# A change to a kernel

A Trainium2 kernel in raw Bass. Each change is traced through the code before it is run; then its result is given, and at the end why.

## The inputs

From the reference program:

~~~python
D_MODEL = 1024
BATCH = 1
SEQ = 512
DEPTH = 1
GRID_W = 64
CTX_LEN = 256
NA_HEADS = 8
NA_HEAD_DIM = 64
NA_WIDTH = NA_HEADS * NA_HEAD_DIM
NA_KH = 8
NA_KW = 16
NA_QB_W = 16
NA_KB_W = NA_QB_W + NA_KW
NA_NCB = GRID_W // NA_QB_W
HG_HEADS = 4
HG_DK = 128
HG_WIDTH = HG_HEADS * HG_DK
HG_CHUNK = 64
MIX_WIDTH = NA_WIDTH + HG_WIDTH
IN_COLS = 3 * NA_WIDTH + 5 * HG_WIDTH
PEER_HEADS = 8
PEER_NKEYS = 128
PEER_EXPERTS = PEER_NKEYS * PEER_NKEYS
PEER_TOPK = 16
PEER_DQ = 256
PEER_BLOCK = 128
N_MOD = 6
EPS = 1e-6
DEPTH_2 = 2
N_MEM = 256
HEAD_DIM = 64
N_MEM_HEADS = 4
MEM_WIDTH = N_MEM_HEADS * HEAD_DIM
CONV_WIDTH = D_MODEL - MEM_WIDTH
CONV_K = 3
N_Q_HEADS = CONV_WIDTH // HEAD_DIM
N_KV_HEADS = 4
GROUP = N_Q_HEADS // N_KV_HEADS
Q_WIDTH = N_Q_HEADS * HEAD_DIM
KV_WIDTH = N_KV_HEADS * HEAD_DIM
A_PROJ = 3 * CONV_WIDTH + MEM_WIDTH
B_PROJ = Q_WIDTH + MEM_WIDTH
WINDOW = 128
BLOCK = 128
REL_BUCKETS = 32
REL_MAX_DIST = 128
N_A = DEPTH_2 // 2
N_B = DEPTH_2 - N_A
def setup_inputs(seed=0):
    out = dict(first_inputs(seed))
    for name, value in second_inputs(seed + 1).items():
        if name != "x":
            out[name + "_2"] = value
    return out
def setup_inputs(seed=0):
    import zlib
    import numpy as np
    out = dict(_drawn_inputs(seed))
    spreads = {}
    factors = {'b_mod': 3.397,
     'norm1': 3.205,
     'na_rpb': 8.0,
     'hg_lb': 3.259,
     'hg_norm': 4.134,
     'kv_norm_2': 6.553,
     'b_sinks_2': 8.0,
     'mem_norm_2': 8.0}
    for name, (base, spread) in spreads.items():
        noise = np.random.default_rng([zlib.crc32(name.encode()), seed]).standard_normal(out[name].shape)
        drawn = base * np.exp(spread * noise) if base else spread * noise
        out[name] = jnp.asarray(drawn.astype(out[name].dtype))
    for name, factor in factors.items():
        out[name] = (out[name] * factor).astype(out[name].dtype)
    return out
~~~

## The kernel

This version passes the check below. Parts that the changes do not touch are left out, as marked.

~~~python
from contextlib import ExitStack
import numpy as np
import concourse.bass as bass
from concourse import mybir
from concourse.alu_op_type import AluOpType as ALU
ACT = mybir.ActivationFunctionType
AX = mybir.AxisListType
F32 = mybir.dt.float32
F32R = mybir.dt.float32r
U32 = mybir.dt.uint32
ds = bass.ds
P = 128
D, T, L, MEM = 1024, 512, 256, 256
KC = D // P
TT, LT = T // P, L // P
# ... lines 16 to 44 left out
        self.engine, self.sem, self.done, self.turn = engine, sem, 0, 0
# ... lines 46 to 50 left out
        self.before, self.per, self.turn, self.done = self.done, per, i * per + self.done, 0
# ... lines 52 to 54 left out
def program(nc, io, out):
# ... lines 56 to 60 left out
    ps = whole.enter_context(nc.psum_tensor("ps", [P, 8, 512], F32))
# ... lines 62 to 87 left out
    def project(pe, u, it, bank, rhs, pieces=1):
# ... lines 89 to 114 left out
    def split_hi(act, parts, u, t, pieces=1):
        weights_in(act, u, t, pieces)
        act.wait_ge(mm_done[u], turns[u] + t)
        act.activation(parts[0][:, u, :, :], wslot[:, u, :, :], ACT.Copy).then_inc(hi_ready[u], 1)
# ... lines 119 to 121 left out
    def rhs_hi(act, parts, src):
        for k in range(KC):
            act.activation(parts[2][:, k, :], src[:, k, :], ACT.Copy).then_inc(rhs_hi_ready, 1)
# ... lines 125 to 128 left out
    def product(pe, parts, u, t, bank, hi, lo, n=KC, chunk_in=None):
# ... lines 130 to 239 left out
    def att_pe(pe, a, i, before, fresh=lambda u: None, between=lambda u: None):
# ... lines 241 to 282 left out
    def att_act(act, a, i, after=lambda v: None):
# ... lines 284 to 290 left out
        def turned_probs(u):
# ... lines 292 to 294 left out
            act.activation(a.pT[:, u % 2, 0:n], turn_bank(a, u)[:, 0:n], ACT.Copy).then_inc(att_pT_ready, 1)
# ... lines 296 to 313 left out
    with ctx_mem:
        ctxT = sb("ctxT", [P, KC, L], on=ctx_mem)
        rstds = sb("rstds", [P, T + L + MEM], on=ctx_mem)
        na_stack = ctx_mem.enter_context(ExitStack())
        na_bias = sb("na_bias", [P, NA_H, 16, GRID_W], on=na_stack)
        with ExitStack() as local:
# ... lines 320 to 344 left out
            sum_bank = [ps[:, 4, :], ps[:, 5, 0:L], ps[:, 6, 0:MEM]]
            mod_bank = [ps[0:2, u, 0:2 * P] for u in range(MS)]
            ends = [KC, KC + KC // 2, 2 * KC]
            rstd_of = [rstds[:, 0:T], rstds[:, T:T + L], rstds[:, T + L:]]
# ... lines 349 to 351 left out
            with nc.Block() as block:
# ... lines 353 to 385 left out
                def _(pe):
# ... lines 387 to 413 left out
                    for g, (t0, k) in enumerate(groups):
# ... lines 415 to 417 left out
                        else:
                            for b in range(2):
                                mm = pe.matmul(sum_bank[1 if t0 == TT else 2], ones[:, :], sq[:, g % SQ, b * L:(b + 1) * L],
# ... lines 421 to 435 left out
                def _(act):
# ... lines 437 to 446 left out
                    with act.Fori(0, 6 * KC // 2 // MS) as i:
                        for u in range(MS):
                            projected(act, u, i)
                            act.activation(mod_rows[:, ds(i * (MS * 2 * P) + u * 2 * P, 2 * P)], mod_bank[u], ACT.Copy).then_inc(evacuated[u], 1)
# ... lines 451 to 487 left out
        with nc.Block() as block:
            @block.vector
            def _(dve):
                for dst, src, N, a, r in ((hT, xT, T, 0, rstds[:, 0:T]), (ctxT, ctxT, L, 1, rstds[:, T:T + L])):
# ... lines 492 to 500 left out
        with ExitStack() as local:
            qT = sb("na_q", [P, 2, T], on=local)
            kT = sb("na_k", [P, 2, T + L], on=local)
            v = sb("na_v", [P, 2, TT + LT, P], on=local)
            bias = sb("na_bias_now", [P, 2, 2, 16 * GRID_W], on=local)
            zeros = sb("na_zeros", [P, L], on=local)
            colmask = sb("na_colmask", [P, GRID_W], on=local)
            staged, k_done, pair_out, mask_in, na_v = sem("na_staged"), sem("na_k_done"), sem("na_pair_out"), sem("na_mask_in"), sem("na_chain")
            units = []
            for par in range(2):
                for h in range(2):
                    for t in range(TT):
                        off = (NA_KH - 1 - 2 * t) * GRID_W
                        hp = slice(64 * h, 64 * h + 64)
                        units.append(dict(q=qT[hp, par, t * P:(t + 1) * P], k=[(kT[hp, par, 0:T], T), (kT[hp, par, T:T + L], L)], sink=None,
# ... lines 516 to 521 left out
            STAGED = 5
            with nc.Block() as block:
# ... lines 524 to 530 left out
                def _(pe):
                    def project_rows(r, u):
                        pe.wait_ge(staged, STAGED * r + (u + STAGED))
                        weights_in(pe, u, r)
                        for k in range(KC):
                            mm = pe.matmul(ps[:, 7, :], wslot[:, u, k, :], hT[:, k, :], start=k == 0, stop=k == KC - 1)
                        mm.then_inc(mm_done[0] if u == 0 else k_done, 1)
                    def project_ctx(r):
                        pe.wait_ge(staged, STAGED * r + (2 + STAGED))
                        weights_in(pe, 2, r)
                        for c in range(LT):
                            for k in range(KC):
                                pe.matmul(ps[:, 7, L + c * P:L + (c + 1) * P], ctxT[:, k, c * P:(c + 1) * P], wslot[:, 2, k, :], start=k == 0, stop=k == KC - 1)
                        for k in range(KC):
                            mm = pe.matmul(ps[:, 7, 0:L], wslot[:, 1, k, :], ctxT[:, k, :], start=k == 0, stop=k == KC - 1)
                        mm.then_inc(mm_done[1], 1)
                    def project_v(r):
                        pe.wait_ge(staged, STAGED * r + (4 + STAGED))
                        for t in range(TT):
                            for k in range(KC):
                                mm = pe.matmul(ps[:, 7, t * P:(t + 1) * P], hT[:, k, t * P:(t + 1) * P], wslot[:, 2, k, :], start=k == 0, stop=k == KC - 1)
                        mm.then_inc(mm_done[2], 1)
                    def turn(i, more):
# ... lines 554 to 556 left out
                        def fresh(u):
                            if u % U == 0:
                                pe.wait_ge(staged, STAGED * 2 * i + STAGED * (u // U + 2))
                        def between(u):
                            r, step = 2 * i + (u // U + 1), u % U
                            if u < U or (more and u < 2 * U):
                                if step == 1:
                                    project_rows(r, 0)
                                elif step == 2:
                                    project_rows(r, 1)
                                elif step == 4:
                                    project_ctx(r)
                                elif step == 6:
                                    project_v(r)
                        att_pe(pe, a, i, accumulator_free, fresh, between)
                    pe.sem_inc(staged, STAGED)
                    pe.sem_inc(pair_out, 1)
                    project_rows(0, 0)
                    project_rows(0, 1)
                    project_ctx(0)
                    project_v(0)
# ... lines 578 to 581 left out
                def _(act):
                    def stage_q(r, par):
                        act.wait_ge(mm_done[0], turns[0] + r + 1)
                        act.activation(qT[:, par, :], ps[:, 7, :], ACT.Copy, scale=DH ** -0.5).then_inc(staged, 1)
                    def stage_k(r, par):
                        act.wait_ge(k_done, r + 1)
                        act.activation(kT[:, par, 0:T], ps[:, 7, :], ACT.Copy).then_inc(staged, 1)
                    def stage_ctx(r, par):
                        act.wait_ge(mm_done[1], turns[1] + r + 1)
                        act.activation(kT[:, par, T:T + L], ps[:, 7, 0:L], ACT.Copy).then_inc(staged, 1)
                        act.activation(v[:, par, TT:TT + LT, :].rearrange("p t n -> p (t n)"), ps[:, 7, L:2 * L], ACT.Copy).then_inc(staged, 1)
                    def stage_v(r, par):
                        act.wait_ge(mm_done[2], turns[2] + r + 1)
                        act.activation(v[:, par, 0:TT, :].rearrange("p t n -> p (t n)"), ps[:, 7, :], ACT.Copy).then_inc(staged, 1)
                    def turn(i, more):
                        def pair_done(par):
                            act.wait_ge(att_weighted, a.at(i) + U * (par + 1))
                            act.activation(yT[:, ds(2 * i + par, 1), :].rearrange("p a t -> p (a t)"), ps[:, 6, :], ACT.Copy).then_inc(pair_out, 1)
                        def after(u):
# ... lines 601 to 603 left out
                            if u < U or more:
# ... lines 605 to 622 left out
                def _(dve):
# ... lines 624 to 628 left out
                    def turn(i, more):
                        def between(u):
                            if u % U == 2 and (u < U or more):
# ... lines 632 to 637 left out
                        link.loop(i, att_links(a) + 2)
                        turn(i, True)
                    link.end(TURNS - 1)
                    turn(TURNS - 1, False)
            end_ring(3, PAIRS)
            a.end(TURNS)
        na_stack.close()
        with ExitStack() as local:
            pairs = sb("hg_pairs", [P, 2, LEVELS + 1, CH], on=local)
            go = sb("hg_go", [P, 2, T], on=local)
            q = sb("hg_q", [P, T], on=local)
            gate = sb("hg_gate", [P, T], on=local)
            v = sb("hg_v", [P, TT + LT, P], on=local)
            f = sb("hg_f", [P, 2, T + L], on=local)
            key = sb("hg_key", [P, 2, T + L], on=local)
            b = sb("hg_b", [P, 2, T + L], on=local)
            cut = sb("hg_cut", [P, LEVELS, T], on=local)
            kd = sb("hg_kd", [P, T + L], on=local)
            eb = sb("hg_eb", [P, 2, T], on=local)
            qe = sb("hg_qe", [P, 2, T], on=local)
            kdT = sb("hg_kdT", [P, TT + LT, P], on=local)
            masked = sb("hg_masked", [P, 2, LEVELS + 1, CH], on=local)
            at_ = sb("hg_at", [P, 2, NCH, CH], on=local)
            state = sb("hg_state", [P, 2, NCH, P], on=local)
            cur = sb("hg_cur", [P, 5], on=local)
            sq = sb("hg_sq", [P, T], on=local)
            next_q = sb("hg_next_q", [P, T], on=local)
            next_f = sb("hg_next_f", [P, 2, T + L], on=local)
            next_v = sb("hg_next_v", [P, TT + LT, P], on=local)
            next_g = sb("hg_next_g", [P, T], on=local)
            consts_in, hg_v, lb_ready = sem("hg_consts_in"), sem("hg_chain"), sem("hg_lb_ready")
            HG_LINKS = 1 + 1 + 1 + 2 * (1 + (NCH - 2) + NCH) + 2
            staged, v_copied, gates, logs, args, exps, cuts = sem("hg_staged"), sem("hg_v_copied"), sem("hg_gates"), sem("hg_logs"), sem("hg_args"), sem("hg_exps"), sem("hg_cuts")
            multiplied, masked_ready, kd_ready, turned, kdT_ready, states_summed = (sem("hg_multiplied"), sem("hg_masked_ready"), sem("hg_kd_ready"),
                                                                           sem("hg_turned"), sem("hg_kdT_ready"), sem("hg_states_summed"))
            states_ready, read_out, squared, summed, meaned, rooted, head_done = (sem("hg_states_ready"), sem("hg_read_out"), sem("hg_squared"), sem("hg_summed"),
                                                                       sem("hg_meaned"), sem("hg_rooted"), sem("hg_head_done"))
            COL0 = 3 * NA_H * DH
            HW = HG_H * DK
            order = [list(range(NCH)), list(range(NCH))[::-1]]
            last_of = [lambda c: c * CH + CH - 1, lambda c: c * CH]
            def halves(x, n, d):
                half = CH >> (n + 1)
                y = x.rearrange("p (b e j) -> p b e j", e=2, j=half)
                lo, hi = y[:, :, 0, :], y[:, :, 1, :]
                return (hi, lo, lo[:, :, half - 1:half]) if d == 0 else (lo, hi, hi[:, :, 0:1])
            with nc.Block() as block:
                @block.sync
                def _(sp):
                    sp.dma_start(pairs[:, :, :, :].rearrange("p a l t -> p (a l t)"), io["const_pairs"]).then_inc(consts_in, 16)
                    sp.dma_start(go[:, :, :].rearrange("p a t -> p (a t)"), io["const_go"]).then_inc(consts_in, 16)
                    with sp.Fori(0, HG_H) as i:
                        for u in (0, 1, 3, 4, 2):
                            load_weights(sp, u, i, (wslot[:, u, :, :], weights(io["w_in"], i * DK + (COL0 + u * HW))))
                STAGED = 8
                @block.tensor
                def _(pe):
                    def project_rows(r, u, bank, ctx):
                        weights_in(pe, u, r)
                        for k in range(KC):
                            mm = pe.matmul(bank, wslot[:, u, k, :], hT[:, k, :], start=k == 0, stop=k == KC - 1)
                        if ctx is not None:
                            for k in range(KC):
                                mm = pe.matmul(ctx, wslot[:, u, k, :], ctxT[:, k, :], start=k == 0, stop=k == KC - 1)
                        mm.then_inc(mm_done[u], 1)
                    def project_v(r, tiles):
                        for t in tiles:
                            if t == 0:
                                weights_in(pe, 3, r)
                            src, c = (hT, t) if t < TT else (ctxT, t - TT)
                            bank = ps[:, 7, t * P:(t + 1) * P] if t < TT else ps[:, 5, L + c * P:L + (c + 1) * P]
                            for k in range(KC):
                                mm = pe.matmul(bank, src[:, k, c * P:(c + 1) * P], wslot[:, 3, k, :], start=k == 0, stop=k == KC - 1)
                            if t == TT + LT - 1:
                                mm.then_inc(mm_done[3], 1)
                    def project_q_forward(r):
                        project_rows(r, 0, ps[:, 0, :], None)
                        project_rows(r, 1, ps[:, 1, :], ps[:, 3, 0:L])
                    def project_g(r):
                        pe.wait_ge(staged, STAGED * r + 5)
# ... lines 718 to 724 stand in the diff
                        pe.wait_ge(head_done, i + 1)
                        for d in range(2):
                            pe.wait_ge(kd_ready, 2 * i + d + 1)
                            if d:
                                pe.wait_ge(kdT_ready, 4 * i + 2)
# ... lines 730 to 735 stand in the diff
                            for c in order[d][:-1]:
                                pe.matmul(ps[:, 6, c * P:(c + 1) * P], kdT[:, c, :], v[:, c, :], start=True, stop=True)
                            c = order[d][-1]
# ... lines 739 to 748 stand in the diff
                            for c in range(NCH):
# ... lines 750 to 755 stand in the diff
                                mm.then_inc(multiplied, 1)
                                if more and d == 0:
                                    project_v(i + 1, [c + 2])
                            if more and d == 0:
# ... lines 760 to 767 stand in the diff
                                mm = pe.matmul(ps[:, 7, c * CH:(c + 1) * CH], state[:, d, c, :], qe[:, d, c * CH:(c + 1) * CH], start=False, stop=d == 1)
                        mm.then_inc(read_out, 1)
                        pe.wait_ge(squared, i + 1)
                        pe.matmul(ps[:, 6, :], ones[:, :], sq[:, :], start=True, stop=True).then_inc(summed, 1)
                    pe.sem_inc(head_done, 1)
                    pe.sem_inc(masked_ready, 1)
                    pe.sem_inc(read_out, 1)
                    project_q_forward(0)
                    project_v(0, range(TT + LT))
                    project_g(0)
                    project_backward(0)
                    with pe.Fori(0, HG_H - 1) as i:
                        head(i, True)
                    head(HG_H - 1, False)
                @block.scalar
                def _(act):
                    def stage_rows(r, u, dst, src, ctx_dst=None):
# ... lines 785 to 791 stand in the diff
                        stage_rows(r, 1, next_f[:, 0, 0:T], ps[:, 1, :], next_f[:, 0, T:])
                    def stage_v(r):
                        stage_rows(r, 3, next_v[:, 0:TT, :].rearrange("p t n -> p (t n)"), ps[:, 7, :],
                                   next_v[:, TT:, :].rearrange("p t n -> p (t n)"))
                    def stage_g(r):
                        stage_rows(r, 4, next_g[:, :], ps[:, 7, :])
                    def stage_backward(r):
                        stage_rows(r, 2, next_f[:, 1, 0:T], ps[:, 7, :], next_f[:, 1, T:])
                    def decays(i, d):
                        act.wait_ge(args, 4 * i + 2 * d + 1)
                        act.activation(kd[:, :], kd[:, :], ACT.Exp).then_inc(exps, 1)
                        act.activation(eb[:, d, :], b[:, d, 0:T], ACT.Exp).then_inc(exps, 1)
                    def cut_decays(i, d):
                        act.wait_ge(args, 4 * i + 2 * d + 2)
                        act.activation(cut[:, :, :], cut[:, :, :], ACT.Exp).then_inc(exps, 1)
                    def turned_keys(i, d):
                        act.wait_ge(turned, 2 * i + d + 1)
                        if d:
                            act.wait_ge(states_summed, 2 * i + 1)
                        act.activation(kdT[:, 0:TT, :].rearrange("p t n -> p (t n)"), ps[:, 4, :], ACT.Copy).then_inc(kdT_ready, 1)
                        act.activation(kdT[:, TT:, :].rearrange("p t n -> p (t n)"), ps[:, 5, 0:LT * P], ACT.Copy).then_inc(kdT_ready, 1)
                    def head(i, more):
                        act.wait_ge(staged, STAGED * i + STAGED)
                        act.activation(q[:, :], next_q[:, :], ACT.Silu)
                        act.activation(f[:, :, :], next_f[:, :, :], ACT.Sigmoid).then_inc(gates, 1)
                        act.wait_ge(head_done, i + 1)
                        act.activation(gate[:, :], next_g[:, :], ACT.Silu)
                        act.wait_ge(gates, 2 * i + 2)
                        act.activation(f[:, :, :], f[:, :, :], ACT.Ln).then_inc(logs, 1)
                        decays(i, 0)
                        if more:
                            stage_q(i + 1)
                        cut_decays(i, 0)
                        if more:
                            stage_forward(i + 1)
                        turned_keys(i, 0)
                        if more:
                            act.wait_ge(v_copied, i + 1)
                            stage_v(i + 1)
                        decays(i, 1)
                        if more:
                            stage_g(i + 1)
                        cut_decays(i, 1)
                        turned_keys(i, 1)
                        if more:
                            stage_backward(i + 1)
                        act.wait_ge(read_out, i + 2)
                        act.activation(sq[:, :], ps[:, 7, :], ACT.Square).then_inc(squared, 1)
                        act.wait_ge(meaned, i + 1)
                        act.activation(rstd[:, :], rstd[:, :], ACT.Sqrt).then_inc(rooted, 1)
                    act.activation(lb[:, 0, :, :], lb[:, 0, :, :], ACT.Sigmoid).then_inc(lb_ready, 1)
                    stage_q(0)
                    stage_forward(0)
                    stage_v(0)
                    stage_g(0)
                    stage_backward(0)
                    with act.Fori(0, HG_H - 1) as i:
                        head(i, True)
                    head(HG_H - 1, False)
                @block.vector
                def _(dve):
                    link = Chain(dve, hg_v)
                    dve.wait_ge(lb_ready, 1)
                    link(dve.tensor_scalar(lb[:, 1, :, :], lb[:, 0, :, :], -1.0, 1.0, ALU.mult, ALU.add))
                    lbs = lb[:, :, :, :].rearrange("p e d h -> p (e d) h")
                    dve.wait_ge(consts_in, 32)
                    def head(i):
                        dve.tensor_copy(cur[:, 0:4], lbs[:, :, ds(i, 1)].rearrange("p a h -> p (a h)"))
                        link(dve.tensor_copy(cur[:, 4:5], vA[:, ds(i + ROWS_A["hg_norm"], 1)]))
                        dve.wait_ge(read_out, i + 1)
                        dve.wait_ge(staged, STAGED * i + 5)
                        dve.tensor_copy(v[:, :, :], next_v[:, :, :]).then_inc(v_copied, 1)
                        dve.wait_ge(gates, 2 * i + 1)
                        for d in range(2):
                            last = dve.tensor_scalar(f[:, d, :], f[:, d, :], cur[:, 2 + d:3 + d], cur[:, d:d + 1], ALU.mult, ALU.add)
                        link(last)
                        dve.tensor_scalar(key[:, :, :], f[:, :, :], -1.0, 1.0, ALU.mult, ALU.add).then_inc(gates, 1)
                        dve.wait_ge(logs, i + 1)
                        for d in range(2):
                            go_ctx = go[:, 1, 0:1].broadcast_to([P, L])
                            flip = (lambda x: x) if d == 0 else (lambda x: x[:, ::-1])
                            dve.tensor_tensor_scan(flip(b[:, d, 0:T]), flip(go[:, d, :]), flip(f[:, d, 0:T]), 0.0, ALU.mult, ALU.add)
                            last = dve.tensor_tensor_scan(flip(b[:, d, T:T + L]), go_ctx, flip(f[:, d, T:T + L]), 0.0, ALU.mult, ALU.add)
                        link(last)
                        for d in range(2):
                            b4 = b[:, d, 0:T].rearrange("p (c j) -> p c j", j=CH)
                            end = b4[:, :, CH - 1:CH] if d == 0 else b4[:, :, 0:1]
                            ctx_end = b[:, d, T + L - 1:T + L] if d == 0 else b[:, d, T:T + 1]
# ... lines 880 to 882 left out
                            dve.tensor_tensor(kd[:, T:T + L], ctx_end.broadcast_to([P, L]), b[:, d, T:T + L], ALU.subtract).then_inc(args, 1)
# ... lines 884 to 915 left out
                            for c in range(NCH):
# ... lines 917 to 920 left out
                                dve.tensor_reduce(at_[:, d, c, :], masked[:, n % 2, :, :].rearrange("p l t -> p t l"), AX.X, ALU.add).then_inc(masked_ready, 1)
# ... lines 922 to 978 left out
    with ExitStack() as local:
# ... lines 980 to 1008 left out
        with nc.Block() as block:
# ... lines 1010 to 1018 left out
            def _(act):
                for t in range(TT):
                    act.wait_ge(h_turned, t + 1)
                    act.activation(htok[:, t, :], ps[:, 2 * (t % 2):2 * (t % 2) + 2, :].rearrange("p b n -> p (b n)"), ACT.Copy).then_inc(h_left, 1)
# ... lines 1023 to 1037 left out
        with nc.Block() as block:
# ... lines 1039 to 1104 left out
            def _(act):
                def route(r):
                    for side in range(2):
                        act.wait_ge(mm_done[side], turns[side] + r + 1)
                        act.activation(qT[:, side, :], ps[:, 4 + side, :], ACT.Copy).then_inc(q_ready, 1)
                    act.wait_ge(keys_turned, r + 1)
                    act.activation(keysT[:, :, :].rearrange("p s n -> p (s n)"), ps[:, 6, 0:2 * P], ACT.Copy).then_inc(q_ready, 1)
                    act.wait_ge(scored, r + 1)
                    act.wait_ge(top_done, r)
                    for side in range(2):
                        act.activation(s[:, side, :, :].rearrange("p t n -> p (t n)"), ps[:, 6 + side, :], ACT.Copy).then_inc(s_ready, 1)
# ... lines 1116 to 1121 left out
                def diags(h, t):
                    act.wait_ge(wgt_done, h * TT + t + 1)
                    for k in range(TOPK):
                        n = t * TOPK + k
                        act.wait_ge(v_used, h * PER + (n + 1 + CREDIT - DIAGS))
                        act.activation(diag[:, k % DIAGS, :], ident[:, :], ACT.Copy, scale=wgt[:, n:n + 1]).then_inc(diag_done, 1)
# ... lines 1128 to 1260 left out
    def memory_attention(name, layer, w_q, q0):
        PAIRS = 2
        with ExitStack() as local:
# ... lines 1264 to 1273 left out
            with nc.Block() as block:
# ... lines 1275 to 1297 left out
                def _(act):
                    with act.Fori(0, PAIRS) as i:
                        act.wait_ge(att_weighted, a.at(i))
                        projected(act, 0, i)
                        act.activation(qT[:, :], ps[:, 0, :], ACT.Copy, scale=DH ** -0.5).then_inc(evac, 1)
                        att_act(act, a, i)
                        act.wait_ge(att_weighted, a.at(i) + a.n)
                        act.activation(yT[:, i + CONV // P, :], ps[:, 6, :], ACT.Copy).then_inc(pair_out, 1)
# ... lines 1306 to 1320 left out
    def feed_forward(name, layer):
# ... lines 1322 to 1328 left out
        with ExitStack() as local:
# ... lines 1330 to 1336 left out
            with nc.Block() as block:
# ... lines 1338 to 1362 left out
                def _(act):
# ... lines 1364 to 1366 left out
                    for kind, f0, n, b, count in stages:
                        def turn(i, last):
                            t = i + b
                            if kind == "in":
                                for m in range(per):
# ... lines 1372 to 1375 left out
                                    act.activation(hid_hi[:, ds(i * per + m, 1), :].rearrange("p a t -> p (a t)"), hidden[:, m, :],
                                                   ACT.Copy).then_inc(hid_hi_ready, 1)
# ... lines 1378 to 1419 left out
    with ExitStack() as local:
# ... lines 1421 to 1427 left out
        with nc.Block() as block:
# ... lines 1429 to 1441 left out
            def _(act):
# ... lines 1443 to 1445 left out
                def turn(i, last):
                    act.wait_ge(evacuated[1], left[1] + i)
                    projected(act, 0, i)
                    act.activation(uu[:, :], ps[:, 0, :], ACT.Copy).then_inc(evacuated[0], 1)
# ... lines 1450 to 1488 left out
    with ExitStack() as local:
# ... lines 1490 to 1512 left out
        with nc.Block() as block:
# ... lines 1514 to 1545 left out
            def _(act):
                with act.Fori(0, HALVES) as i:
                    act.wait_ge(att_weighted, a.at(i))
                    for j in range(GROUP):
                        projected(act, j, i)
                        act.activation(qT[:, j, :], ps[:, j, :], ACT.Copy, scale=DH ** -0.5).then_inc(evac, 1)
                    def tile_done(j):
                        act.wait_ge(att_weighted, a.at(i) + PERJ * (j + 1))
                        act.activation(yT[:, i * GROUP + j, :], ps[:, 6 + j % 2, :], ACT.Copy).then_inc(tile_out, 1)
# ... lines 1555 to 1632 left out
def layout(inputs):
    a = {k: np.ascontiguousarray(np.asarray(v)) for k, v in inputs.items()}
    rows = lambda x: x.reshape(-1, P)
    out = {
        "x": a["x"].reshape(T, D), "ctx": a["ctx"].reshape(L, D), "mem": a["mem_2"].reshape(MEM, D),
# ... lines 1638 to 1662 left out
~~~

## The check

Each version is built for the chip and then run in the instruction-level simulator with its race detector on. The run must end, and the outputs must be finite and agree with the reference within bounds. A version can fail by a data race, a semaphore race, a deadlock, NaN or inf, wrong values, a read of memory that it has not written, or a refusal by the build. The simulator fills memory that was never written with NaN and refuses most reads of bytes that still belong to an earlier tile. The race detector takes semaphore waits and drains, with what follows from them, as order. Queue order serves between TensorE's matmuls and transposes, except in the row-tile case below; on another engine it does not order a compute instruction's write after an earlier compute instruction's read, whatever the distance. It also counts as data races, when nothing orders them, two engines on one PSUM bank and 32-partition quadrant, reads included; two matmuls from different row tiles of one tiling mode into one bank and quadrant; and two Pool instructions in which different Q7 cores both read or both write the same 16 partitions, the cores being counted from each operand's start partition. A wait on an engine's compute instruction covers its earlier compute instructions. Most reads of SBUF or PSUM bytes last written under another tensor's name are refused, padding included.

## Change 1, to the kernel above

~~~diff
--- before.py
+++ after.py
@@ -718,7 +718,7 @@
                         project_rows(r, 4, ps[:, 7, :], None)
                     def project_backward(r):
                         pe.wait_ge(staged, STAGED * r + 6)
-                        project_rows(r, 2, ps[:, 7, :], ps[:, 5, L:2 * L])
+                        project_rows(r, 2, ps[:, 7, :], ps[:, 3, 0:L])
                     def head(i, more):
                         if more:
                             project_q_forward(i + 1)
@@ -730,6 +730,11 @@
                             for t in range(TT + LT):
                                 mm = pe.transpose(ps[:, 4 + t // 4, t % 4 * P:(t % 4 + 1) * P], kd[:, t * P:(t + 1) * P], ident[:, :])
                             mm.then_inc(turned, 1)
+                            if more and d == 0:
+                                project_v(i + 1, [0, 1])
+                            if more and d == 1:
+                                pe.wait_ge(masked_ready, 8 * i + 5)
+                                project_backward(i + 1)
                             pe.wait_ge(kdT_ready, 4 * i + 2 * d + 2)
                             if d:
                                 pe.wait_ge(states_ready, 2 * i + 1)
@@ -739,10 +744,6 @@
                             for t in range(LT):
                                 mm = pe.matmul(ps[:, 6, c * P:(c + 1) * P], kdT[:, TT + t, :], v[:, TT + t, :], start=t == 0, stop=t == LT - 1)
                             mm.then_inc(states_summed, 1)
-                            if more and d == 0:
-                                project_v(i + 1, [0, 1])
-                            if more and d == 1:
-                                project_backward(i + 1)
                             pe.wait_ge(cuts, 2 * i + d + 1)
                             if more and d == 0:
                                 pe.wait_ge(staged, STAGED * (i + 1) + 3)
@@ -750,6 +751,8 @@
                                 n = NCH * d + c
                                 tok_ = slice(c * CH, (c + 1) * CH)
                                 pe.wait_ge(masked_ready, 8 * i + max(n - 1, 0) + 1)
+                                if more and d == 1 and c == 1:
+                                    pe.wait_ge(staged, STAGED * (i + 1) + STAGED)
                                 for l in range(LEVELS + 1):
                                     lhs, rhs = (cut[:, l, tok_], cut[:, l, tok_]) if l < LEVELS else (key[:, d, tok_], q[:, tok_])
                                     mm = pe.matmul(ps[:, 2 * (n % 2) + l // 4, (l % 4) * P:(l % 4 + 1) * P], lhs, rhs, start=True, stop=True)
@@ -760,8 +763,6 @@
                                 project_g(i + 1)
                         pe.wait_ge(masked_ready, 8 * i + 9)
                         pe.wait_ge(states_ready, 2 * i + 2)
-                        if more:
-                            pe.wait_ge(staged, STAGED * (i + 1) + STAGED)
                         for c in range(NCH):
                             for d in range(2):
                                 pe.matmul(ps[:, 7, c * CH:(c + 1) * CH], v[:, c, :], at_[:, d, c, :], start=d == 0, stop=False)
@@ -785,7 +786,7 @@
                         act.wait_ge(mm_done[u], turns[u] + r + 1)
                         act.activation(dst, src, ACT.Copy).then_inc(staged, 1)
                         if ctx_dst is not None:
-                            act.activation(ctx_dst, ps[:, 3, 0:L] if u == 1 else ps[:, 5, L:2 * L], ACT.Copy).then_inc(staged, 1)
+                            act.activation(ctx_dst, ps[:, 5, L:2 * L] if u == 3 else ps[:, 3, 0:L], ACT.Copy).then_inc(staged, 1)
                     def stage_q(r):
                         stage_rows(r, 0, next_q[:, :], ps[:, 0, :])
                     def stage_forward(r):
~~~

### Trace

1. The diff, hunk by hunk.
 - `project_backward`: the ctx half goes to `ps[:, 3, 0:L]` (bank 3) instead of `ps[:, 5, L:2 * L]`.
 - PE `head`, after `turned`: `project_v(i + 1, [0, 1])` for d=0. For d=1, a new wait `masked_ready >= 8 * i + 5`, then `project_backward(i + 1)`.
 - Both calls are removed from after `states_summed`.
 - Chunk loop: wait `staged >= STAGED * (i + 1) + STAGED` at d=1, c=1.
 - The same wait is removed before the read-out matmuls into bank 7.
 - ACT `stage_rows`: ctx source is bank 5 for u=3, otherwise bank 3.

2. Source and destination agreement. u=1 writes bank 3 and is read from bank 3. u=3 writes `ps[:, 5, L + c * P:...]` and is read from bank 5. u=2 now writes and is read from bank 3. All agree, 256 columns each.

3. `staged` counts per round: q 1, forward 2 (3), v 2 (5), g 1 (6), backward 2 (8). This matches `STAGED = 8`. `project_backward(r)` waits for 8r+6, which covers g leaving bank 7, but not the two backward copies of that round (7 and 8).

4. Does early `project_v(i + 1, [0, 1])` hit a live bank 7? Head i-1 read bank 7 for `Square`, and PE waited `squared`. Any later reading in that head is before `head_done`, whose exact line is left out. PE waits `head_done >= i + 1` before the d loop. For i=0 that value comes from PE's own `sem_inc`, so it gives no order after ACT; `stage_backward(0)` reads bank 7 and bank 3. For bank 7, `kd_ready >= 1` intervenes: ACT's `decays` follows `stage_backward(0)`, and its `exps` appears to feed DVE's kd on left-out lines. The ACT wait `staged >= 8` precedes `gates`, `logs` and then the DVE's `args`, so the printed chain also puts kd work after staging. Bank 7 closes on that, but only after `kd_ready`.

5. Bank 3 inside the steady loop, d=1. Chunk n uses banks `2 * (n % 2) + l // 4`: n=3 uses 2 and 3, n=4 uses 0 and 1, n=5 uses 2 and 3. `masked_ready` starts each head at 8i+1, so 8i+5 means masks 0..3 are done and bank 3 is free. Backward then fills bank 3; n=4 leaves it alone. n=5 is d=1, c=1, and waits for `staged >= 8(i+1)+8`, so ACT has left bank 3. Closed.

6. Deadlock at the moved `project_backward`? It needs `staged >= 8(i+1)+6`, given by `stage_g`, which needs `mm_done[4]` from `project_g(i + 1)`, issued at the end of d=0. ACT then does `cut_decays(i, 1)`, `turned_keys(i, 1)` (`turned` is already incremented), then `stage_backward`. No cycle in printed lines. The removed read-out wait is covered by the c=1 wait earlier in the same queue.

7. Bank 3 across rounds: who writes it next after backward? `project_q_forward(i + 1)` at the top of `head`, through `project_rows(r, 1, ps[:, 1, :], ps[:, 3, 0:L])`. For i>=1, head i-1 waited `staged >= 8i+8` at c=1, so the previous ACT reads are done. For example head 1 writes round 2 forward after the wait for 16. Closed for i>=1.

8. Head 0. The prologue runs `project_q_forward(0)`, `project_v(0, ...)`, `project_g(0)` (waits 5), `project_backward(0)` (waits 6, writes bank 3, increments `mm_done[2]`). Next PE instruction group: `head(0, True)` starts with `project_q_forward(1)`. Its only wait is `weights_in(pe, u, 1)`, about weight arrival. It writes bank 0, bank 1, then `ps[:, 3, 0:L]`. Meanwhile ACT's `stage_backward(0)` waits `mm_done[2]`, copies bank 7 (`staged` 7), then reads `ps[:, 3, 0:L]` (`staged` 8). Does PE wait for 8 before that write? `head_done` comes after `project_q_forward`, and `kd_ready` later still. The largest `staged` value waited for is 6. The body of `weights_in` is left out, but slots 0 and 1 of round 1 are freed by PE's own reads, and this block's loader loop shows no dependence on ACT's staging.

9. The consequence: the PE write of round 1 forward ctx and ACT's read of round 0 backward ctx share bank 3 and all quadrants with nothing ordering them. Previously the backward ctx sat in bank 5, next written after `kd_ready`. The Trainium skill's PSUM page requires guarding by bank and quadrant across engines. Timing may let ACT finish first, since sixteen matmuls and weight loads precede the write; the values may be right, but the detector takes waits as order, not timing.

10. Weighing: the steady rounds, counts and deadlock paths close. The one open place is the first trip, where `project_q_forward(1)` writes bank 3 with only `staged >= 6` behind it. The forecast is a data race on PSUM bank 3 between TensorE and ScalarE, with an unseen wait in `weights_in` as the small doubt.

Verdict before the run: it fails with a data race (chance of passing: 7 in 100).

### Result

The version failed with a data race.

~~~text
PsumBankConflict: PSUM bank conflict (core 0): PE WRITE(ps) and the earlier Activation READ(ps) both use PSUM bank 3, partitions 0-31, and nothing orders them: the earlier instruction is Activation instruction #157 and engine PE is only synchronized with Activation instructions through #155.
Prior Instruction I-2766 : ACT Activation out=[dt.float32@hg_next_f_set+1280:[[1536, 128], [1, 256]]] in=[dt.float32@ps_set+1536:[[4096, 128], [1, 256]], 0, 1, 0] func=ActivationFunctionType.Copy  update:S[hg_staged]++1
Current Instruction I-2369 :  PE Matmult out=[dt.float32@ps_set+1536:[[4096, 128], [1, 256]]] in=[dt.float32@ctxT_set:[[2048, 128], [1, 256]], dt.float32@wring_set+1024:[[6144, 128], [1, 128]]] start_tensor_calc=True stop_tensor_calc=False tile_size=(128, 128) tile_position=(0, 0) 
~~~

## Trying a fix

Step 8 found this fault. ACT #157 is round 0's second `stage_backward` copy, `staged` 8; PE knows ACT only through #155, the copy that makes `staged` 6. I-2369 opens round 1's ctx product into bank 3. One prologue wait for `STAGED` must separate them.

~~~diff
--- before.py
+++ after.py
@@ -778,4 +778,5 @@
                     project_g(0)
                     project_backward(0)
+                    pe.wait_ge(staged, STAGED)
                     with pe.Fori(0, HG_H - 1) as i:
                         head(i, True)
~~~

The wait for 8 covers both copies of `stage_backward(0)`, so banks 3 and 7 are free before `head(0, True)`. ACT reaches 8 from prologue products alone, so no cycle arises, and no count changes. Later heads are covered by the wait at d=1, c=1. The remaining risk is the moved `masked_ready` wait for `8 * i + 5`, which rests on the order of left-out DVE lines, or another hidden conflict; both look small. Chance of passing: 88 in 100.

The patched version passed the check.

The run confirms that a wait for 8 after the prologue removes the conflict and that the `masked_ready` wait for `8 * i + 5`, which change 1 adds rather than moves, neither deadlocks nor races in the simulator; the patched version was not run on a chip. The patch cures the fault. It gives up the overlap of all of `project_q_forward(1)` with the last ACT copies. A wait for `STAGED * r` before `project_rows(r, 1, ...)` would hold back less, though no run tried it.

## Why change 1 failed

The deciding rule is the checker's bank and quadrant rule: two engines on one PSUM bank and quadrant need an order between them, reads included. The Trainium skill's PSUM page backs it for the chip.

Before the change, bank 3 was last read in the prologue at `staged` 3, which the wait for 5 in `project_g` covers.

A chip has no ordering here either: a late ACT copy could collide or read overwritten sums. Sixteen matmuls precede the write, so the copy may finish first, but no wait ensures it; this was not run on a chip.

The trace in hindsight. The forecast was right. Step 8 decided it, by comparing the 6 that PE had waited for with the 8 that ACT's bank 3 copy gives, and the message bears out the pair named in step 9. Step 4 relied on left-out lines for `kd_ready`, and step 8 on the left-out body of `weights_in`; the message settles the latter, since PE was synchronized only through #155. The patched version's pass supports steps 5 to 7, and step 4 for later heads, in the simulator, with no deadlock or other race found. It does not test step 4's `kd_ready` argument for head 0, because the added wait for 8 already puts bank 7's last prologue read before that head.

To carry over. When a product moves to another PSUM bank and the wait that guards its evacuation stands in the loop body, check the first trip after the prologue too: find the next writer of the new bank, and see whether a wait before it already covers the evacuation.
